# A change to a kernel

A Trainium2 kernel in raw Bass. Each change is traced through the code before it is run; then its result is given, and at the end why.

## The inputs

From the reference program:

~~~python
D_MODEL = 1024
BATCH = 1
SEQ = 256
DEPTH = 2
N_HEADS = 16
N_KV_GROUPS = 2
HEADS_PER_GROUP = N_HEADS // N_KV_GROUPS
HEAD_DIM = 64
N_KV_PARTS = 6
N_BRANCH = 3
L_CMP = 32
STRIDE_CMP = 16
L_SLC = 64
N_SEL = 16
WINDOW = 512
Q_CHUNK = 64
CONV_WIDTH = 31
FFN_HIDDEN = -(-(8 * D_MODEL) // (3 * 256)) * 256
EPS = 1e-6
NEG = -1e30
FORCE = 1e9
DEPTH_2 = 1
N_MEM = 256
D_MIX = D_MODEL
ML_HEADS = 4
ML_DH = D_MIX // 2 // ML_HEADS
ML_W = ML_HEADS * ML_DH
ML_CHUNK = 64
CONV_W = 4
FX_HEADS = 8
FX_DH = (D_MIX - ML_W) // FX_HEADS
FX_W = FX_HEADS * FX_DH
Q_BLOCK = 128
X_HEADS = 4
X_DH = D_MODEL // X_HEADS
D_FF = 4 * D_MODEL
IN_SIZES = (2 * ML_W, ML_W, ML_W, ML_HEADS, ML_HEADS, FX_W, FX_W, FX_W, FX_HEADS)
IN_COLS = 4 * ML_W + 2 * ML_HEADS + 3 * FX_W + FX_HEADS
_drawn_inputs = setup_inputs
def setup_inputs(seed=0):
    out = dict(first_inputs(seed))
    for name, value in second_inputs(seed + 1).items():
        if name != "x":
            out[name + "_2"] = value
    return out
def setup_inputs(seed=0):
    import zlib
    import numpy as np
    out = dict(_drawn_inputs(seed))
    spreads = {}
    factors = {'a_ln_b': 3.12,
     'cmp_pos_k': 8.0,
     'b_norm': 4.921,
     'ml_conv_b_2': 8.0,
     'ml_b_i_2': 64.0,
     'ml_b_f_2': 34.936,
     'fx_b_f_2': 26.168,
     'ln_x_2': 5.077,
     'ln_mem_2': 3.583}
    for name, (base, spread) in spreads.items():
        noise = np.random.default_rng([zlib.crc32(name.encode()), seed]).standard_normal(out[name].shape)
        drawn = base * np.exp(spread * noise) if base else spread * noise
        out[name] = __import__('jax').numpy.asarray(drawn.astype(out[name].dtype))
    for name, factor in factors.items():
        out[name] = (out[name] * factor).astype(out[name].dtype)
    return out
~~~

## The kernel

This version passes the check below. Parts that the changes do not touch are left out, as marked.

~~~python
from contextlib import ExitStack
import concourse.bass as bass
from concourse import mybir
F32 = mybir.dt.float32
F32R = mybir.dt.float32r
ACT = mybir.ActivationFunctionType
ALU = mybir.AluOpType
AX = mybir.AxisListType
P = 128
S, D = 256, 1024
TT = S // P
KT = D // P
EPS = 1e-6
NEG = -1e30
TAPS, TAPS2 = 31, 4
# ... lines 16 to 25 left out
SLOT = 2048
# ... lines 27 to 29 left out
VECS = [("a_norm", 8), ("a_pw1_b", 16), ("a_dw_b", 8), ("a_ln_g", 8), ("a_ln_b", 8),
        ("kv_norm", 8), ("b_norm", 8), ("ffn_norm", 16), ("final_norm", 8), ("ln1_2", 8),
        ("ml_conv_b_2", 8), ("ln_x_2", 8), ("ln_mem_2", 8), ("ln2_2", 8)]
CONV, FFN0, NSA, FFN1, MEM, MID, IN2, CROSS, FF, LAST = range(10)
def build_kernel(nc, a, out):
    col, n = {}, 0
    for name, rows in VECS:
        col[name] = n
# ... lines 38 to 40 left out
    with ctx:
# ... lines 42 to 45 left out
        def sem(name):
            return ctx.enter_context(nc.semaphore(name))
# ... lines 48 to 50 left out
        scaled = sb("scaled", [P, TT, D])
        xn_both = sb("xn", [P, 2, KT, S], F32R)
        xn = xn_both[:, 0, :, :], xn_both[:, 1, :, :]
# ... lines 54 to 56 left out
        PAD = TAPS - 1
# ... lines 58 to 64 left out
        ident = sb("ident", [P, P])
        ones = sb("ones", [P, P])
        mean_w = sb("mean_w", [P, P])
        vecT = sb("vecT", [P, P])
# ... lines 69 to 75 left out
        eps_col = sb("eps_col", [P, 1])
        posT = sb("posT", [P, 2, 32])
        soft = sb("soft", [P, 3, 800])
        softf = soft[:, :, :].rearrange("p a b -> p (a b)")
        pt = sb("pt", [P, 2, 1024])
        ptf = pt[:, :, :].rearrange("p a b -> p (a b)")
        ssq = sb("ssq", [P, 20])
        msq = sb("msq", [P, 20])
        root_diag = sb("root_diag", [P, TT, P])
        rstd = sb("rstd", [P, 20])
# ... lines 86 to 101 left out
        bank = [ctx.enter_context(nc.psum_tensor(f"bank{i}", [P, 512], F32)) for i in range(8)]
# ... lines 103 to 113 left out
        vecs = ptf[:, 0:P]
        taps = vf[0:TAPS + TAPS2, 0:D]
# ... lines 116 to 165 left out
        vecs_loaded = sem("vecs_loaded")
        taps_loaded = sem("taps_loaded")
        pos_loaded = sem("pos_loaded")
        vecs_loaded_pool = sem("vecs_loaded_pool")
# ... lines 170 to 191 left out
        consts_built = sem("consts_built")
        bias_built = sem("bias_built")
        h_ready = sem("h_ready")
        ss_ready = sem("ss_ready")
        ms_ready = sem("ms_ready")
        rstd_ready = sem("rstd_ready")
        root_diag_ready = sem("root_diag_ready")
# ... lines 199 to 203 left out
        turned = sem("turned")
        xn_ready = sem("xn_ready")
        acc_done = sem("acc_done")
        out_ready = sem("out_ready")
        pre_turned = sem("pre_turned")
        pre_copied = sem("pre_copied")
# ... lines 210 to 215 stand in the diff
        conv_out = sem("conv_out")
        bias_loaded = sem("bias_loaded")
        bias_added = sem("bias_added")
        tiles_summed = sem("tiles_summed")
        offset_ready = sem("offset_ready")
# ... lines 221 to 282 left out
        chunks, chunk_of, freed, is_split, used_cols = [], {}, [], [], []
        def chunk(stage, parts, by=None, to_split=True, cols=SLOT):
            chunk_of.setdefault(stage, []).append(len(chunks))
            used_cols.append(cols)
            chunks.append(parts)
            freed.append(by or (slots_used, 1 + sum(sm is slots_used for sm, _ in freed)))
            is_split.append(to_split)
        def kn(s, n, k=KT):
            return s[:, 0:k * n].rearrange("p (k n) -> p k n", n=n)
        def by_rows(w):
            return w.rearrange("(k p) n -> p k n", p=P)
        def wide(stage, w, start, width, by=None):
            chunk(stage, [(lambda s: kn(s, width), by_rows(w)[:, :, start:start + width])], by,
                  cols=KT * width)
        def pair(stage, w, start, other, by):
            chunk(stage, [(lambda s, b=b: kn(s, 256)[:, :, P * b:P * b + P], by_rows(w)[:, :, c:c + P])
                          for b, c in enumerate((start, other))], by)
        def half_rows(stage, w, start, by):
            for k in range(2):
                chunk(stage, [(lambda s: kn(s, 512, 4), by_rows(w)[:, 4 * k:4 * k + 4, start:start + 512])],
                      by if k else None)
        def tall(stage, w, k, acc, tiles):
            chunk(stage, [(lambda s: kn(s, D, 2), by_rows(w)[:, k:k + 2, :])],
                  (acc_done, acc) if k + 2 == tiles else None)
        def residual(stage, w, acc):
            for c in range(2):
# ... lines 309 to 316 stand in the diff
            for g in range(FC + 1):
                if g < FC:
                    for ft in (2 * g, 2 * g + 1):
                        pair(stage + "_in", w, P * ft, F + P * ft, (up_done, UP0[stage] + ft + 1))
                if g:
# ... lines 322 to 326 left out
        def phi_chunk(b, name):
            chunk("phi", [(lambda s, q=q: s[DH * q:DH * q + DH, 0:16 * DH].rearrange("p (m e) -> p m e", e=DH),
# ... lines 329 to 332 left out
        wide("gates", a["b_w_in"][0], D, 48, (q_done, 1))
# ... lines 334 to 347 left out
        chunk("rows", [(lambda s, n=n, m=m: kn(s, ROWS)[:, :, 32 * n:32 * n + m], by_rows(w_in2)[:, :, c0:c0 + m])
                       for n, (c0, m) in enumerate(((2048, 32), (2052, 32), (3592, 8)))], (in2_done, 12), cols=KT * ROWS)
# ... lines 350 to 370 left out
            def through(c):
                while at[0] <= min(c, len(chunks) - 1):
                    if is_split[at[0]]:
                        emit(at[0], nth[at[0]])
                    at[0] += 1
            return through
        stage_before = {FFN0: "pw2", NSA: "ffn0_out", FFN1: "b_out", MID: "ffn1_out", CROSS: "out2",
# ... lines 378 to 380 left out
        turning = [CONV, FFN0, NSA, FFN1, IN2, MEM, CROSS, FF]
        gains = {CONV: [("a_norm", 0)], FFN0: [("ffn_norm", 0)], NSA: [("kv_norm", 0), ("b_norm", 0)],
                 FFN1: [("ffn_norm", 8)], IN2: [("ln1_2", 0)], MEM: [("ln_mem_2", 0)],
                 CROSS: [("ln_x_2", 0)], FF: [("ln2_2", 0)]}
        xn_before, n = {}, 0
        for k in turning:
            xn_before[k] = n
            n += 4 * len(gains[k])
        h_order = [FFN0, NSA, FFN1, MID, IN2, CROSS, FF, LAST]
        residuals = [FFN0, NSA, FFN1, MID, CROSS, FF, LAST]
# ... lines 391 to 394 left out
        h_before, n = {}, 0
        for k in h_order:
            h_before[k] = n
            n += TT if k == IN2 else 2 * TT
        def h_part(k, t, c):
# ... lines 400 to 406 stand in the diff
            return 2 * t if k == FFN1 and c == 0 else 4 + 2 * t + c
        def tok(t):
            return slice(P * t, P * t + P)
        block = ctx.enter_context(nc.Block())
        vec_loads, tap_loads, pos_loads = [], [], []
        for name, rows in VECS:
            s = a[name]
# ... lines 414 to 425 stand in the diff
                sp.dma_start(h[:, t, :], a["x"][0].rearrange("(t p) n -> p t n", p=P)[:, t, :]
                             ).then_inc(x_loaded[t], 16)
            def shifted_copies(ft):
                n = CONV_PE.index(ft)
                slot = n % RING
                sp.wait_ge(u_stored[n], 16)
                if n == 0:
                    sp.wait_ge(quad_set, RING)
                if n >= RING:
                    sp.wait_ge(quad_done, n - RING + 1)
                for g in range(NQ):
                    w = SPAN - (g == NQ - 1)
# ... lines 438 to 444 stand in the diff
                if c == max(conv_at):
                    sp.wait_ge(quad_loaded[(len(CONV_PE) - 1) % RING], 16 * NQ * (len(CONV_PE) // RING))
                if c >= RAWS:
                    last = c - RAWS
                    if is_split[last]:
# ... lines 450 to 452 left out
                for place, src in parts:
                    sp.dma_start(place(raw[c % RAWS]), src).then_inc(raw_loaded[c % RAWS], 16)
            for t in range(TT):
                sp.wait_ge(out_ready, t + 1)
                sp.dma_start(out[0].rearrange("(t p) n -> p t n", p=P)[:, t, :],
                             scaled[:, t, :]).then_inc(out_stored, 16)
            sp.wait_ge(out_stored, 32)
        @block.gpsimd
        def _(pool):
            nc.gpsimd.memset(ident[:, :], 0.0).then_inc(pool_step, 1)
            nc.gpsimd.memset(nhalf[:, :], -0.5).then_inc(pool_step, 1)
            nc.gpsimd.memset(eps_col[:, :], EPS).then_inc(pool_step, 1)
            pool.wait_ge(pool_step, 3)
            nc.gpsimd.affine_select(out=ident[:, :], in_=ident[:, :], compare_op=ALU.not_equal, fill=1.0,
                                    base=0, pattern=[[-1, P]], channel_multiplier=1).then_inc(consts_built, 1)
            for dst, src in pool_loads:
                pool.dma_start(dst, src).then_inc(vecs_loaded_pool, 16)
            def root(k):
                for t in range(TT):
                    c = TT * k + t
# ... lines 473 to 482 stand in the diff
            nc.gpsimd.memset(valid[:, :], 1.0).then_inc(pool_step, 1)
            nc.gpsimd.memset(ones[:, :], 1.0).then_inc(pool_step, 1)
            nc.gpsimd.iota(dist8[:, 0:P], pattern=[[8, P]], base=0, channel_multiplier=-8,
                           allow_small_or_imprecise_dtypes=True).then_inc(pool_step, 1)
# ... lines 487 to 491 left out
            def mask(m, pattern, base, step):
                nc.gpsimd.affine_select(out=m, in_=m, compare_op=ALU.is_ge, fill=NEG, base=base,
                                        pattern=pattern, channel_multiplier=step).then_inc(consts_built, 1)
# ... lines 495 to 500 left out
            nc.gpsimd.affine_select(out=valid[:, :], in_=valid[:, :], compare_op=ALU.is_ge, fill=0.0,
                                    base=-31, pattern=[[0, 1]], channel_multiplier=1).then_inc(consts_built, 1)
            for n, ft in enumerate(CONV_PE):
                pool.wait_ge(glu_done, ft + 1)
                pool.dma_start(u_rows[ft], u[:, ft, :]).then_inc(u_stored[n], 16)
            root(FFN0)
            pool.wait_ge(h_ready, h_count(FFN0, 1))
            pool.wait_ge(consts_built, 9)
# ... lines 509 to 515 left out
            root(NSA)
# ... lines 517 to 521 left out
            for k in (FFN1, MEM, MID, IN2):
                root(k)
            pool.wait_ge(rstd_ready, TT * IN2 + TT)
            nc.gpsimd.tensor_tensor(rr[:, :], rstd[:, TT * MID:TT * MID + TT], rstd[:, TT * IN2:TT * IN2 + TT],
# ... lines 526 to 528 left out
                                    ALU.add).then_inc(ml_ms, 1)
            pool.wait_ge(ml_ms, 1)
            nc.gpsimd.tensor_tensor(den[:, 5, :], den[:, 4, :], nhalf[:, :], ALU.pow).then_inc(ml_rstd, 1)
            for k in (CROSS, FF, LAST):
                root(k)
# ... lines 534 to 541 stand in the diff
                if m >= SPLITS:
                    sc.wait_ge(*freed[of_split[m - SPLITS]])
                n = used_cols[c]
                nc.scalar.activation(split_slot[m % SPLITS][0][:, 0:n], raw[c % RAWS][:, 0:n],
                                     ACT.Copy).then_inc(split_hi, 1)
            through = splitter(split)
            def square(k, src, t, ready):
                sc.wait_ge(*ready)
                nc.scalar.activation(scaled[:, t, :], src[:, t, :], ACT.Square, scale=D ** -0.5,
                                     accum_out=ssq[:, TT * k + t:TT * k + t + 1]).then_inc(ss_ready, 1)
            def h_square(k, t):
                square(k, h, t, (h_ready, h_count(k, t)))
            def diagonals_of(k):
                before = diag_order.index(k) - 1
                if before >= 0:
                    last = diag_order[before]
                    sc.wait_ge(*((r_turned, r_order.index(last) + 1) if last in r_order else (turned, 4)))
                for t in range(TT):
                    if k == IN2:
                        sc.wait_ge(rr_ready, 1)
                        scale = rr[:, t:t + 1]
                    else:
                        sc.wait_ge(rstd_ready, TT * k + t + 1)
                        scale = rstd[:, TT * k + t:TT * k + t + 1]
                    nc.scalar.activation(root_diag[:, t, :], ident[:, :], ACT.Copy,
                                         scale=scale).then_inc(root_diag_ready, 1)
            def take_hi(k, which=0, ns=range(4)):
                name, off = gains[k][which]
                for n in ns:
                    if which == 0:
                        sc.wait_ge(turned, 4 * turning.index(k) + n + 1)
                    for kt in (2 * n, 2 * n + 1):
                        g = col[name] + off + kt
                        x = nc.scalar.activation(xn[0][:, kt, :], bank[n][:, S * (kt % 2):S * (kt % 2) + S], ACT.Copy,
                                                 scale=vecT[:, g:g + 1])
                    x.then_inc(xn_hi, 1)
            def boundary(k):
                last = last_before(added[k])
                through(last + (2 if k in (NSA, IN2) else 1))
                take_hi(k, ns=(0, 1))
                through(last + 2)
                h_square(added[k], 0)
# ... lines 584 to 594 stand in the diff
                sc.dma_start(dst, src).then_inc(pos_loaded, 16)
            sc.wait_ge(pre_copied, 1)
            take_hi(CONV)
            def conv_evac(n):
                ft = CONV_PE[n]
                sc.wait_ge(quad_done, n + 1)
                nc.scalar.activation(v[:, ft, :], bank[4 + n % 4][:, 0:S], ACT.Identity,
                                     bias=vecT[:, col["a_dw_b"] + ft:col["a_dw_b"] + ft + 1]
                                     ).then_inc(conv_out, 1)
            def square_about_pivot(j):
                sc.wait_ge(centred, j + 1)
                part = u[:, SQUARES[j], PAD:PAD + S]
                nc.scalar.activation(part, part, ACT.Square).then_inc(squared, 1)
            def small_loads():
                for b, name in enumerate(("phi_k_w2", "phi_v_w2")):
                    sc.dma_start(phi2[:, b, :], a[name]).then_inc(small_loaded, 16)
                sc.dma_start(gain_row[:, :], a["a_pw2_b"].broadcast_to([P, D])).then_inc(bias_loaded, 16)
                sc.wait_ge(pads_zero, 1)
                for b, (name, m) in enumerate((("fx_b_f_2", FXH), ("ml_b_f_2", MLH), ("ml_b_i_2", MLH))):
# ... lines 614 to 620 stand in the diff
                    small_loads()
# ... lines 622 to 628 stand in the diff
            nc.scalar.activation(msq[:, 18:19], eps_col[:, :], ACT.Sqrt)
            conv_evac(3)
            square_about_pivot(0)
            conv_evac(4)
            square_about_pivot(1)
            square_about_pivot(2)
            for t in range(TT):
                sc.wait_ge(quad_done, 6 + t)
                nc.scalar.activation(v[:, 7, tok(t)], bank[LAST_BANK[t]][:, tok(t)], ACT.Identity,
                                     bias=vecT[:, col["a_dw_b"] + 7:col["a_dw_b"] + 8]).then_inc(conv_out, 1)
            for t in range(TT):
                sc.wait_ge(centred, 4 + t)
                part = u[:, 7, PAD + P * t:PAD + P * t + P]
                nc.scalar.activation(part, part, ACT.Square).then_inc(squared, 1)
            sc.wait_ge(offset_ready, 1)
            nc.scalar.activation(offset, offset, ACT.Square).then_inc(offset_squared, 1)
            sc.wait_ge(var_ready, 1)
            nc.scalar.activation(ln_rstd, ln_rstd, ACT.Sqrt, bias=eps_col[:, :]).then_inc(std_ready, 1)
            nc.scalar.activation(msq[:, 17:18], eps_col[:, :], ACT.Silu)
            for t in range(TT):
                for ft in range(KT):
# ... lines 650 to 652 left out
                    nc.scalar.activation(v[:, ft, tok(t)], v[:, ft, tok(t)], ACT.Silu,
                                         bias=vecT[:, col["a_ln_b"] + ft:col["a_ln_b"] + ft + 1],
                                         scale=vecT[:, col["a_ln_g"] + ft:col["a_ln_g"] + ft + 1]
                                         ).then_inc(silu_ready, 1)
                    if first or ft % 2:
                        part = (slice(None), slice(ft if first else ft - 1, ft + 1), tok(t))
                        sc.wait_ge(silu_ready, n + 1)
                        nc.scalar.activation(xn[0][part], v[part], ACT.Copy).then_inc(silu_hi, 1)
            def ffn_act(which, between=None):
                stage = f"ffn{which}"
                def copy_gate(ft):
                    b = slice(S * (ft % 4), S * (ft % 4) + S)
                    sc.wait_ge(first_tile, WIDE0[stage] // 2 + ft + 1)
                    nc.scalar.activation(softf[:, b], bank[2 * (ft % 2)][:, 0:S], ACT.Copy).then_inc(half_copied, 1)
                def copy_up(ft):
                    b = slice(S * (ft % 4), S * (ft % 4) + S)
                    sc.wait_ge(up_done, UP0[stage] + ft + 1)
# ... lines 670 to 672 left out
                def silu(ft):
                    b = slice(S * (ft % 4), S * (ft % 4) + S)
                    sc.wait_ge(gate_scaled, FT * which + ft + 1)
                    nc.scalar.activation(softf[:, b], softf[:, b], ACT.Silu).then_inc(gate_act, 1)
                def hidden_hi(ft):
                    b = slice(S * (ft % 4), S * (ft % 4) + S)
                    sc.wait_ge(glu_done, UP0[stage] + ft + 1)
# ... lines 680 to 704 left out
            def nsa_exp(i):
                s = scores_of(i)
                sc.wait_ge(shifted, i + 1)
                for n, piece in enumerate(NSA_PIECES):
                    x = nc.scalar.activation(s[:, piece], s[:, piece], ACT.Exp, scale=-1.0,
                                             bias=nmax[:, i % 2, n:n + 1], accum_out=rsum[:, i % 2, n:n + 1])
# ... lines 711 to 760 left out
            def out_hi(pv, dst, src):
                sc.wait_ge(pv_done, pv)
                nc.scalar.activation(dst, src, ACT.Copy).then_inc(o_hi, 1)
# ... lines 764 to 780 left out
            sc.dma_start(gain_row[:, :], a["final_norm"].rearrange("(a n) -> a n", a=1)
                         .broadcast_to([P, D])).then_inc(gains_loaded, 16)
# ... lines 783 to 792 left out
            sc.dma_start(gain_row[:, :], a["ln_f_2"].rearrange("(a n) -> a n", a=1)
                         .broadcast_to([P, D])).then_inc(last_gain_loaded, 16)
# ... lines 795 to 826 left out
            def mlstm_exp(i):
# ... lines 828 to 830 left out
                nc.scalar.activation(w[:, S:3 * P], w[:, S:3 * P], ACT.Exp,
                                     bias=rcol[:, 1, i:i + 1]).then_inc(ml_exp, 1)
# ... lines 833 to 838 left out
            def fx_exp(i):
# ... lines 840 to 843 left out
                nc.scalar.activation(s[:, P:3 * P], s[:, P:3 * P], ACT.Exp, scale=-1.0,
                                     bias=nmax[:, i % 2, 1:2],
# ... lines 846 to 859 left out
            nc.scalar.activation(mlsq, num[:, :, 0:MLD], ACT.Square).then_inc(act_link, 1)
# ... lines 861 to 913 left out
            for g in range(D_FF // S):
                through(chunk_of["ff_in"][g] + 2)
                n = UP0["ff"] + g
                sc.wait_ge(up_done, n + 1)
# ... lines 918 to 923 left out
                sc.wait_ge(glu_done, n + 1)
# ... lines 925 to 932 left out
        def _(ve):
            links = [0]
            def link(x):
                links[0] += 1
                x.then_inc(dve_link, 1)
                ve.wait_ge(dve_link, links[0])
# ... lines 939 to 945 left out
            def take(k, which=0, ns=range(4)):
                name, off = gains[k][which]
                for n in ns:
                    ve.wait_ge(xn_hi, xn_before[k] + 4 * which + n + 1)
                    for kt in (2 * n, 2 * n + 1):
                        g = col[name] + off + kt
                        x = nc.vector.scalar_tensor_tensor(
                            out=xn[1][:, kt, :], in0=bank[n][:, S * (kt % 2):S * (kt % 2) + S],
                            scalar=vecT[:, g:g + 1], in1=xn[0][:, kt, :].bitcast(F32),
                            op0=ALU.mult, op1=ALU.subtract)
                    x.then_inc(xn_ready, 1)
            def add(k, t, c, scale=None):
                ve.wait_ge(acc_done, 4 * residuals.index(k) + ends(k).index((t, c)) + 1)
# ... lines 959 to 965 left out
            def boundary(k, of=None):
                a = added[k]
                last, scale = last_before(a), None
                if of is None:
# ... lines 970 to 972 left out
                    take(k, ns=(0, 1))
# ... lines 974 to 976 left out
                else:
                    scale = rstd[:, TT * of:TT * of + TT]
# ... lines 979 to 982 left out
                    take(k, ns=(0, 1))
                    add(a, 1, 1, scale)
                take(k, ns=(2, 3))
                through(last + 3)
            def copy_rows(k):
                ve.wait_ge(r_turned, r_order.index(k) + 1)
                link(nc.vector.tensor_copy(rows_r, bank[7][:, 0:S]))
            def by_rows_r(dst, src, f):
                return nc.vector.tensor_tensor(dst, src, rows_r.unsqueeze(1).broadcast_to([P, f, S]), ALU.mult)
            nc.vector.memset(gate_bias[:, :], 0.0).then_inc(pads_zero, 1)
# ... lines 993 to 1007 stand in the diff
                    out=u[:, ft, PAD:PAD + S], in0=bank[ft % 4][:, 0:S], scalar=vecT[:, b:b + 1],
# ... lines 1009 to 1014 stand in the diff
            ve.wait_ge(pre_copied, 2)
            for g in range(NQ):
                q = slice(QUAD * g, QUAD * g + QUAD)
                x = nc.vector.tensor_copy(quad_one[q, :], ident[q, q])
            link(x)
            ve.wait_ge(quad_taps_turned, 1)
            link(nc.vector.tensor_copy(quad_taps[:, :, :, :].rearrange("p a f j -> p (a f j)"),
                                       bank[7][:, 0:NQ * KT * ROUNDS]))
            link(nc.vector.memset(quad_taps[P - QUAD:P, :, :, ROUNDS - 1:ROUNDS], 0.0))
# ... lines 1024 to 1040 left out
            ve.wait_ge(glu_done, 2)
            taps_done, tap_done = 0, {}
            for j in range(TAPS):
                if j in glu_at:
                    glu_pw1(glu_at[j])
                    quad_weights(glu_at[j] - 2)
                    if glu_at[j] == 3:
                        ve.wait_ge(pre_turned, 3)
                        nc.vector.tensor_copy(posT[:, :, :].rearrange("p b l -> p (b l)"),
                                              bank[6][:, 0:64]).then_inc(pre_copied, 1)
# ... lines 1051 to 1056 left out
                for ft in CONV_DVE:
                    tap, dst, src = tapT[:, ft, j:j + 1], v[:, ft, :], u[:, ft, j:j + S]
                    b = col["a_dw_b"] + ft
                    if j == 0:
                        ve.wait_ge(glu_done, ft + 1)
# ... lines 1062 to 1118 left out
            def silu_low(g, t):
                tiles = [slice(2 * g, 2 * g + 2)] if g or t else [slice(0, 1), slice(1, 2)]
                for fts in tiles:
                    part = (slice(None), fts, tok(t))
                    ve.wait_ge(silu_hi, NORMED[t][fts.stop - 1])
                    less_hi(xn[1][part], v[part], xn[0][part]).then_inc(silu_lo, 1)
# ... lines 1125 to 1149 left out
            def scale_memory():
                for t in range(TT):
                    ve.wait_ge(rstd_ready, TT * MEM + t + 1)
                    nc.vector.tensor_scalar(memraw[:, t, :], memraw[:, t, :], rstd[:, TT * MEM + t:TT * MEM + t + 1],
                                            None, ALU.mult).then_inc(mem_scaled, 1)
            def glu(which, between=None):
# ... lines 1156 to 1166 left out
                def hidden(ft):
# ... lines 1168 to 1170 left out
                    nc.vector.tensor_tensor(ptf[:, b], ptf[:, b], softf[:, b], ALU.mult).then_inc(glu_done, 1)
# ... lines 1172 to 1221 left out
            for t in range(TT):
                nc.vector.tensor_scalar(vtok[:, t, :, :].rearrange("p b c -> p (b c)"), bank[6][:, S * t:S * t + S],
                                        rstd[:, TT * NSA + t:TT * NSA + t + 1], None, ALU.mult).then_inc(kv_dve, 1)
# ... lines 1225 to 1230 left out
            ve.wait_ge(consts_built, 9)
# ... lines 1232 to 1237 left out
            def nsa_shift(i):
# ... lines 1239 to 1242 left out
                for n, piece in enumerate(NSA_PIECES):
                    t, branch = n // 2, n % 2
                    if t == 0:
                        src, bias = bank[i % 2][:, piece], biases[:, i, 0:P]
                    else:
                        src, bias = bank[2 + i % 2][:, S * branch:S * branch + S], biases[:, i, P:3 * P]
# ... lines 1249 to 1252 left out
            def nsa_inverse(i):
                ve.wait_ge(exp_done, i + 1)
                nc.vector.reciprocal(rcol[:, i % 2, 0:4], rsum[:, i % 2, 0:4]).then_inc(inverse_ready, 1)
# ... lines 1256 to 1269 left out
            def nsa_out(ft):
                ve.wait_ge(o_hi, ft + 1)
                less_hi(xn[1][:, ft, :], bank[6 + ft % 2][:, 0:S], xn[0][:, ft, :]).then_inc(o_ready, 1)
# ... lines 1273 to 1326 left out
            ve.wait_ge(turned, 4 * turning.index(IN2) + 4)
            for t in range(TT):
                ve.wait_ge(rstd_ready, TT * MID + t + 1)
# ... lines 1330 to 1335 left out
            for group in range(2):
# ... lines 1337 to 1347 left out
                for j in range(TAPS2):
                    for f in range(4):
                        ft = 4 * group + f
                        src = u[:, ft, PAD - TAPS2 + 1 + j:PAD - TAPS2 + 1 + j + S]
# ... lines 1352 to 1439 left out
            def ml_shifted(i):
                ve.wait_ge(ml_score, i + 1)
                ve.wait_ge(consts_built, 9)
# ... lines 1443 to 1516 left out
            for i in range(FXH):
# ... lines 1518 to 1522 left out
                if i == FXH - 1:
                    for t in range(TT):
                        ve.wait_ge(o_hi, HEADS // 2 + FXH // 2 + t)
                        less_hi(xn[1][:, 0:MLH, tok(t)], bank[2 * t][:, :].rearrange("p (h c) -> p h c", h=MLH),
                                xn[0][:, 0:MLH, tok(t)]).then_inc(ml_ready, 1)
# ... lines 1528 to 1538 left out
            ve.wait_ge(rstd_ready, TT * CROSS + TT)
            nc.vector.tensor_scalar(rx[:, :], rstd[:, TT * CROSS:TT * CROSS + TT], XSCALE, None, ALU.mult).then_inc(rx_ready, 1)
# ... lines 1541 to 1548 left out
            def x_out(i):
                ve.wait_ge(o_hi, HEADS // 2 + FXH // 2 + TT + i + 1)
                less_hi(xn[1][:, 2 * i:2 * i + 2, :].rearrange("p f t -> p (f t)"), bank[i][:, :],
                        xn[0][:, 2 * i:2 * i + 2, :].rearrange("p f t -> p (f t)")).then_inc(o_ready, 1)
# ... lines 1553 to 1567 left out
            ve.wait_ge(rstd_ready, TT * FF + TT)
            root_ff = rstd[:, TT * FF:TT * FF + TT]
            nc.vector.tensor_tensor(r2[:, :], root_ff, root_ff, ALU.mult)
            for g in range(D_FF // S):
# ... lines 1572 to 1583 left out
                x.then_inc(glu_done, 1)
                f = (slice(None), slice(2 * (g % 2), 2 * (g % 2) + 2))
# ... lines 1586 to 1592 left out
            for t in range(TT):
                ve.wait_ge(rstd_ready, TT * LAST + t + 1)
                nc.vector.scalar_tensor_tensor(out=scaled[:, t, :], in0=h[:, t, :],
                                               scalar=rstd[:, TT * LAST + t:TT * LAST + t + 1], in1=gain_row[:, :],
                                               op0=ALU.mult, op1=ALU.mult).then_inc(out_ready, 1)
        @block.tensor
        def _(te):
            mm = nc.tensor.matmul
            turn_of = [0]
            def weights(stage, n, k, unsplit=False):
                c = chunk_of[stage][n]
                assert c == turn_of[0]
                turn_of[0] += 1
                if not is_split[c]:
                    te.wait_ge(raw_loaded[c % RAWS], loads_through(c))
                    return c, raw[c % RAWS]
                te.wait_ge(*lo_count(c))
                return c, [kn(s, used_cols[c] // k, k) for s in split_slot[nth[c] % SPLITS]]
            def used(c, x):
                x.then_inc(freed[c][0], 1)
            def mm3(dst, left, right, start, stop):
                mm(dst, left[0], right[0], start=start, stop=False)
                mm(dst, left[0], right[1], start=False, stop=False)
                return mm(dst, left[1], right[0], start=False, stop=stop)
# ... lines 1617 to 1633 stand in the diff
                    for kt in range(KT):
                        x = nc.tensor.transpose(bank[kt // 2][:, S * (kt % 2) + P * t:S * (kt % 2) + P * t + P],
                                                memraw[:, t, P * kt:P * kt + P], ident[:, :])
                        if t == TT - 1 and kt % 2:
                            x.then_inc(turned, 1)
            def turn_half(k, half):
                for t in range(TT):
                    te.wait_ge(h_ready, h_part(added[k], t, half))
                    for kt in range(4 * half, 4 * half + 4):
                        x = nc.tensor.transpose(bank[kt // 2][:, S * (kt % 2) + P * t:S * (kt % 2) + P * t + P],
                                                h[:, t, P * kt:P * kt + P], ident[:, :])
                        if t == TT - 1 and kt % 2:
                            x.then_inc(turned, 1)
            def scale_rows(k):
                te.wait_ge(root_diag_ready, TT * diag_order.index(k) + TT)
                for t in range(TT):
                    x = mm(bank[7][:, P * t:P * t + P], ones[:, :], root_diag[:, t, :], start=True, stop=True)
                x.then_inc(r_turned, 1)
            def first_pair(k, stage, b):
                c, w = weights(stage, 0, KT)
                for half in range(2):
                    for j in range(2):
                        for kt in range(4 * half, 4 * half + 4):
                            if j == 0 and kt % 2 == 0:
                                te.wait_ge(xn_ready, xn_before[k] + kt // 2 + 1)
                            x = mm3(bank[(b, 7)[j]][:, S * j:S * j + S], part(w, ALL, kt, slice(P * j, P * j + P)),
                                    part(xn, ALL, kt, ALL), kt == 0, kt == KT - 1)
                        if half == j == 0:
                            turn_half(k, 1)
                used(c, x)
            def features(dst, w, c0, ready=None):
                for kt in range(KT):
                    if ready is not None and kt % 2 == 0:
                        te.wait_ge(xn_ready, ready + kt // 2 + 1)
# ... lines 1668 to 1670 left out
            def both_halves(b, w, c0, kts=range(KT), ready=None):
                whole = bank[b][:, :].rearrange("p (e t) -> p e t", e=2)
                for kt in kts:
                    if ready is not None and kt % 2 == 0:
                        te.wait_ge(xn_ready, ready + kt // 2 + 1)
# ... lines 1676 to 1689 left out
            def first_wide_pair(k, stage):
# ... lines 1691 to 1694 left out
                both_halves(0, w, 0, range(4, KT), xn_before[k]).then_inc(first_tile, 1)
                used(c, both_halves(1, w, P, range(4, KT)))
            def tokens(dst, w, cols, t, k0=0, k1=KT, ready=None, left=None):
                for kt in range(k0, k1):
                    if ready:
                        te.wait_ge(*ready(kt))
# ... lines 1701 to 1704 left out
            def feature_pair(stage, n, b, before=None, ready=None):
                c, w = weights(stage, n, KT)
                if before:
                    te.wait_ge(*before)
                for j in range(2):
                    x = features(bank[b][:, S * j:S * j + S], w, P * j, ready if j == 0 else None)
                used(c, x)
# ... lines 1712 to 1720 left out
            def first_quarter(t, c, w):
                te.wait_ge(shifted, HEADS)
                x = tokens(bank[acc_bank(FFN1, t, 0)][:, :], w, ALL, t, 0, 4, ready=lambda kt: (o_ready, kt + 1))
                if t:
                    used(c, x)
            def residual_product(stage, following, ready=None, heads_in=None):
                for col_half in range(2):
                    for half in range(2):
                        if stage == "b_out" and col_half == half == 0:
                            continue
                        c, w = weights(stage, 2 * col_half + half, 4)
                        for t in range(TT):
                            dst = bank[acc_bank(following, t, col_half)][:, :]
                            x = tokens(dst, w, ALL, t, 4 * half, 4 * half + 4,
                                       ready=ready if col_half == 0 and t == 0 else None,
# ... lines 1736 to 1738 left out
                        if half == 0:
                            used(c, x)
                            if col_half:
                                turn_half(following, 0)
            def down(stage, g, count, ready, following):
                c, w = weights(stage, g, 2)
                te.wait_ge(ffa_ready, ready)
                for t, half in ends(added.get(following, LAST)):
                    if following and 2 * g + 2 == count and t == half == 1:
                        turn_half(following, 0)
                    for q in range(2):
                        kt = 2 * g + q
                        x = mm3(bank[4 + 2 * t + half][:, :], part(ffa, ALL, kt % 4, tok(t)),
                                part(w, ALL, q, slice(512 * half, 512 * half + 512)),
                                kt == 0, kt == count - 1)
                    if kt == count - 1:
                        x.then_inc(acc_done, 1)
# ... lines 1756 to 1767 stand in the diff
                    x = nc.tensor.transpose(bank[5][:, m * k:m * k + m], taps[:, P * k:P * k + P], ident[0:m, 0:m])
                x.then_inc(pre_turned, 1)
            def turn_positions():
                te.wait_ge(pos_loaded, 16 * len(pos_loads))
                for b in range(2):
                    x = nc.tensor.transpose(bank[6][:, 32 * b:32 * b + 32], pos[:, P * b:P * b + P], ident[0:32, 0:32])
                x.then_inc(pre_turned, 1)
            def turn_quads():
                te.wait_ge(pre_copied, 2)
                for q in range(NQ):
                    for g in range(NQ):
                        x = mm(bank[7][QUAD * g:QUAD * g + QUAD, KT * ROUNDS * q:KT * ROUNDS * q + KT * ROUNDS],
                               ident[:, QUAD * q:QUAD * q + QUAD], tapT[:, :, g:g + 4 * ROUNDS:4],
                               start=True, stop=True)
                x.then_inc(quad_taps_turned, 1)
            def conv(n):
                slot = n % RING
                te.wait_ge(quad_built, n + 1)
                if n == 2:
                    te.wait_ge(pre_copied, 3)
                te.wait_ge(quad_loaded[slot], 16 * NQ * (n // RING + 1))
                if n >= 4:
                    te.wait_ge(conv_out, n - 3)
                for j in range(ROUNDS):
                    for q in range(NQ):
                        x = mm(bank[4 + n % 4][QUAD * q:QUAD * q + QUAD, 0:S], quad_w[:, slot, q, j, :],
# ... lines 1794 to 1801 stand in the diff
                    turn_quads()
                if ft == 2:
                    turn_positions()
                if 4 <= ft < 7:
                    conv(ft - 4)
            def sum_over(b, tile, start, stop):
                return mm(bank[b][:, 0:S], mean_w[:, :], tile, start=start, stop=stop)
            te.wait_ge(consts_built, 9)
            te.wait_ge(glu_done, 5)
# ... lines 1811 to 1816 left out
            te.wait_ge(glu_done, KT)
# ... lines 1818 to 1823 left out
            for t in range(TT):
                for j in range(ROUNDS):
                    for q in range(NQ):
                        at = 4 * j + P * t
                        x = mm(bank[LAST_BANK[t]][QUAD * q:QUAD * q + QUAD, tok(t)], quad_w[:, 5 % RING, q, j, :],
# ... lines 1829 to 1919 left out
            te.wait_ge(xn_ready, xn_before[NSA] + 8)
# ... lines 1921 to 1969 left out
            def nsa_pv(p):
# ... lines 1971 to 1987 left out
                mm(bank[6 + p % 2][:, 0:S], cmp_v[j, g, :], cmp_t[j, g, :], start=False, stop=True).then_inc(pv_done, 2)
# ... lines 1989 to 2035 left out
            def mlstm_score(i):
# ... lines 2037 to 2041 left out
                mm(s[:, S:3 * P], v[:, 4 + i, P:S], v[:, i, P:S], start=True, stop=True).then_inc(ml_score, 1)
            def mlstm_pv(i):
# ... lines 2044 to 2049 left out
                mm(dst[:, MLV:2 * MLV], p[:, S:3 * P], mlv[:, 1, i, :], start=False, stop=True).then_inc(ml_num, 1)
# ... lines 2051 to 2209 left out
~~~

## The check

Each version is built for the chip and then run in the instruction-level simulator with its race detector on. The run must end, and the outputs must be finite and agree with the reference within bounds. A version can fail by a data race, a semaphore race, a deadlock, NaN or inf, wrong values, a read of memory that it has not written, or a refusal by the build. The simulator fills memory that was never written with NaN and refuses most reads of bytes that still belong to an earlier tile.

## Change 1, to the kernel above

~~~diff
--- before.py
+++ after.py
@@ -210,6 +210,8 @@
         up_done = sem("up_done")
         gate_act = sem("gate_act")
         first_tile = sem("first_tile")
+        x_scaled = sem("x_scaled")
+        first_root = sem("first_root")
         half_copied = sem("half_copied")
         bank_taken = sem("bank_taken")
         glu_done = sem("glu_done")
@@ -309,8 +311,13 @@
                 half_rows(stage, w, 512 * c, (acc_done, acc + 2 * c + 2))
         UP0 = {"pw1": 0, "ffn0": KT, "ffn1": KT + FT, "ff": KT + 2 * FT}
         WIDE0 = {"ffn0": 0, "ffn1": 2 * FT}
-        for c in range(KT):
+        for k in range(2):
+            chunk("pw1_first", [(lambda s, b=b: kn(s, 256, 4)[:, :, P * b:P * b + P],
+                                 by_rows(a["a_pw1_w"][0])[:, 4 * k:4 * k + 4, D * b:D * b + P]) for b in range(2)],
+                  (up_done, 1) if k else None, cols=1024)
+        for c in range(1, KT):
             pair("pw1", a["a_pw1_w"][0], P * c, D + P * c, (up_done, c + 1))
+        pw1_chunks = chunk_of["pw1_first"][1:] + chunk_of["pw1"]
         residual("pw2", a["a_pw2_w"][0], 0)
         def ffn_chunks(which, acc):
             stage, w, down = f"ffn{which}", a["ffn_w_in"][which], a["ffn_w_out"][which]
@@ -400,7 +407,7 @@
             return h_before[k] + ends(k).index((t, c)) + 1
         def h_count(k, t):
             return h_before[k] + t + 1 if k == IN2 else h_part(k, t, 1)
-        diag_order = [CONV, FFN0, NSA, FFN1, IN2]
+        diag_order = [FFN0, NSA, FFN1, IN2]
         r_order = [FFN0, NSA, FFN1, IN2]
         added = {FFN0: FFN0, NSA: NSA, FFN1: FFN1, IN2: MID, CROSS: CROSS, FF: FF}
         def acc_bank(k, t, c):
@@ -414,12 +421,14 @@
             vec_loads.append((vecs[col[name]:col[name] + rows, :],
                               s.rearrange("(k p) -> k p", p=P) if len(s.shape) == 1 else
                               s.rearrange("a (k p) -> (a k) p", p=P)))
-        tap_loads.append((taps[0:TAPS, :], a["a_dw_w"][0]))
+        for rows in (slice(0, 16), slice(16, TAPS)):
+            tap_loads.append((taps[rows, :], a["a_dw_w"][0][rows, :]))
         tap_loads.append((taps[TAPS:TAPS + TAPS2, :], a["ml_conv_w_2"][0]))
         for b, name in enumerate(("cmp_pos_k", "cmp_pos_v")):
             for g in range(2):
                 pos_loads.append((pos[:, P * b + DH * g:P * b + DH * g + DH], a[name]))
         pool_loads, act_loads = vec_loads[0:3], vec_loads[3:]
+        FIRST_VECS = sum(rows for _, rows in VECS[0:3])
         @block.sync
         def _(sp):
             for t in range(TT):
@@ -438,7 +447,7 @@
                     sp.dma_start(quad_u[QUAD * g:QUAD * g + QUAD, slot, :, 0:w],
                                  u_rows[ft].rearrange("(a c) x -> c a x", c=QUAD)[:, :, g:g + w]
                                  ).then_inc(quad_loaded[slot], 16)
-            conv_at = {8: [2], 9: [3], 10: [4], 11: [5], 12: [6, 7]}
+            conv_at = {9: [2], 10: [3], 11: [4], 12: [5], 13: [6, 7]}
             for c, parts in enumerate(chunks):
                 for ft in conv_at.get(c, []):
                     shifted_copies(ft)
@@ -473,10 +482,9 @@
                     pool.wait_ge(ss_ready, c + 1)
                     nc.gpsimd.tensor_scalar(msq[:, c:c + 1], ssq[:, c:c + 1], EPS, None,
                                             ALU.add).then_inc(ms_ready, 1)
-                    pool.wait_ge(ms_ready, c + 1)
+                    pool.wait_ge(ms_ready, c + 1 - TT)
                     nc.gpsimd.tensor_tensor(rstd[:, c:c + 1], msq[:, c:c + 1], nhalf[:, 0:1],
                                             ALU.pow).then_inc(rstd_ready, 1)
-            root(CONV)
             nc.gpsimd.memset(mean_w[:, :], 1.0 / D).then_inc(pool_step, 1)
             nc.gpsimd.memset(causal[:, :], 0.0).then_inc(pool_step, 1)
             nc.gpsimd.memset(causalT[:, :], 0.0).then_inc(pool_step, 1)
@@ -534,8 +542,8 @@
         @block.scalar
         def _(sc):
             sc.wait_ge(pool_step, 3)
-            nc.scalar.activation(msq[:, 19:20], eps_col[:, :], ACT.Square)
-            for dst, src in act_loads:
+            nc.scalar.activation(msq[:, 19:20], eps_col[:, :], ACT.Sqrt)
+            for dst, src in act_loads[0:6]:
                 sc.dma_start(dst, src).then_inc(vecs_loaded, 16)
             def split(c, m):
                 sc.wait_ge(raw_loaded[c % RAWS], loads_through(c))
@@ -584,11 +592,15 @@
                 take_hi(k, ns=(2, 3))
                 h_square(added[k], 1)
                 through(last + 3)
-            sc.wait_ge(consts_built, 1)
             for t in range(TT):
                 square(CONV, h, t, (x_loaded[t], 16))
-            diagonals_of(CONV)
+                sc.wait_ge(ss_ready, TT * CONV + t + 1)
+                nc.scalar.activation(msq[:, TT * CONV + t:TT * CONV + t + 1], ssq[:, TT * CONV + t:TT * CONV + t + 1],
+                                     ACT.Sqrt, bias=eps_col[:, :]).then_inc(first_root, 1)
             through(0)
+            for dst, src in act_loads[6:]:
+                sc.dma_start(dst, src).then_inc(vecs_loaded, 16)
+            through(1)
             for dst, src in tap_loads:
                 sc.dma_start(dst, src).then_inc(taps_loaded, 16)
             for dst, src in pos_loads:
@@ -614,7 +626,7 @@
                     sc.dma_start(gate_bias[0:m, b:b + 1], a[name].rearrange("a n -> n a")).then_inc(small_loaded, 16)
                 sc.dma_start(gain_ml[:, :], a["ml_norm_2"].broadcast_to([P, MLH * MLD])).then_inc(gains_loaded, 16)
             for ft in range(KT):
-                through(chunk_of["pw1"][ft] + 2)
+                through(pw1_chunks[ft] + 2)
                 if ft >= 5:
                     conv_evac(ft - 5)
                 if ft == KT - 1:
@@ -622,7 +634,8 @@
                 sc.wait_ge(up_done, ft + 1)
                 if ft >= 4:
                     sc.wait_ge(glu_done, ft - 3)
-                nc.scalar.activation(softf[:, S * (ft % 4):S * (ft % 4) + S], bank[ft % 4][:, S:2 * S], ACT.Sigmoid,
+                nc.scalar.activation(softf[:, S * (ft % 4):S * (ft % 4) + S],
+                                     bank[ft % 4 if ft else 7][:, S:2 * S], ACT.Sigmoid,
                                      bias=vecT[:, col["a_pw1_b"] + 8 + ft:col["a_pw1_b"] + 9 + ft]
                                      ).then_inc(gate_act, 1)
             through(chunk_of["pw2"][2])
@@ -993,15 +1006,22 @@
             nc.vector.memset(u[:, :, 0:PAD], 0.0).then_inc(pads_zero, 1)
             for r in range(RING):
                 nc.vector.memset(quad_u[P - QUAD:P, r, :, SPAN - 1:SPAN], 0.0).then_inc(quad_set, 1)
+            for t in range(TT):
+                ve.wait_ge(first_root, t + 1)
+                nc.vector.reciprocal(rstd[:, TT * CONV + t:TT * CONV + t + 1],
+                                     msq[:, TT * CONV + t:TT * CONV + t + 1]).then_inc(rstd_ready, 1)
+                ve.wait_ge(rstd_ready, TT * CONV + t + 1)
+                nc.vector.tensor_scalar(scaled[:, t, :], h[:, t, :], rstd[:, TT * CONV + t:TT * CONV + t + 1], None,
+                                        ALU.mult).then_inc(x_scaled, 1)
             ve.wait_ge(pre_turned, 1)
-            nc.vector.tensor_copy(vecT[:, :], bank[4][:, 0:P]).then_inc(pre_copied, 1)
+            nc.vector.tensor_copy(vecT[:, 0:FIRST_VECS], bank[4][:, 0:FIRST_VECS]).then_inc(pre_copied, 1)
             ve.wait_ge(pre_copied, 1)
             through(0)
-            take(CONV)
-            both = vecT[:, col["ln1_2"]:col["ln1_2"] + KT]
-            nc.vector.tensor_tensor(both, both, vecT[:, col["final_norm"]:col["final_norm"] + KT], ALU.mult)
+            take(CONV, ns=(0, 1))
+            through(1)
+            take(CONV, ns=(2, 3))
             def glu_pw1(ft):
-                through(chunk_of["pw1"][ft] + 2)
+                through(pw1_chunks[ft] + 2)
                 ve.wait_ge(gate_act, ft + 1)
                 b = col["a_pw1_b"] + ft
                 nc.vector.scalar_tensor_tensor(
@@ -1009,6 +1029,9 @@
                     in1=softf[:, S * (ft % 4):S * (ft % 4) + S], op0=ALU.add, op1=ALU.mult).then_inc(glu_done, 1)
             glu_pw1(0)
             ve.wait_ge(pre_turned, 2)
+            link(nc.vector.tensor_copy(vecT[:, FIRST_VECS:P], bank[4][:, FIRST_VECS:P]))
+            both = vecT[:, col["ln1_2"]:col["ln1_2"] + KT]
+            nc.vector.tensor_tensor(both, both, vecT[:, col["final_norm"]:col["final_norm"] + KT], ALU.mult)
             nc.vector.tensor_copy(tapT[:, :, :].rearrange("p k c -> p (k c)"),
                                   bank[5][:, 0:KT * (TAPS + TAPS2)]).then_inc(pre_copied, 1)
             glu_pw1(1)
@@ -1617,17 +1640,6 @@
             def part(pair, *index):
                 return [x[index] for x in pair]
             ALL = slice(None)
-            def turn(k, src=h, between=None):
-                idx = turning.index(k)
-                for t in range(TT):
-                    if t and between:
-                        between()
-                    te.wait_ge(root_diag_ready, TT * diag_order.index(k) + t + 1)
-                    for kt in range(KT):
-                        x = mm(bank[kt // 2][:, S * (kt % 2) + P * t:S * (kt % 2) + P * t + P],
-                               src[:, t, P * kt:P * kt + P], root_diag[:, t, :], start=True, stop=True)
-                        if t == TT - 1 and kt % 2:
-                            x.then_inc(turned, 1)
             def turn_memory():
                 for t in range(TT):
                     te.wait_ge(mem_scaled, t + 1)
@@ -1756,12 +1768,33 @@
                 if 2 * g + 2 < count:
                     used(c, x)
             te.wait_ge(consts_built, 1)
-            def turn_vecs():
+            def turn_first_vecs():
+                te.wait_ge(vecs_loaded_pool, 16 * len(pool_loads))
+                nc.tensor.transpose(bank[4][:, 0:FIRST_VECS], vecs[0:FIRST_VECS, :],
+                                    ident[0:FIRST_VECS, 0:FIRST_VECS]).then_inc(pre_turned, 1)
+            def turn_rows(src, ready, between=None):
+                for t in range(TT):
+                    if t and between:
+                        between()
+                    te.wait_ge(ready, t + 1)
+                    for kt in range(KT):
+                        x = nc.tensor.transpose(bank[kt // 2][:, S * (kt % 2) + P * t:S * (kt % 2) + P * t + P],
+                                                src[:, t, P * kt:P * kt + P], ident[:, :])
+                        if t == TT - 1 and kt % 2:
+                            x.then_inc(turned, 1)
+            turn_rows(scaled, x_scaled, turn_first_vecs)
+            for half in range(2):
+                c, w = weights("pw1_first", half, 4)
+                for j in range(2):
+                    for kt in range(4 * half, 4 * half + 4):
+                        if j == 0 and kt % 2 == 0:
+                            te.wait_ge(xn_ready, xn_before[CONV] + kt // 2 + 1)
+                        x = mm3(bank[(0, 7)[j]][:, S * j:S * j + S], part(w, ALL, kt % 4, slice(P * j, P * j + P)),
+                                part(xn, ALL, kt, ALL), kt == 0, kt == KT - 1)
+                used(c, x)
+            def turn_taps():
                 te.wait_ge(vecs_loaded, 16 * len(act_loads))
-                te.wait_ge(vecs_loaded_pool, 16 * len(pool_loads))
-                nc.tensor.transpose(bank[4][:, 0:P], vecs, ident[:, :]).then_inc(pre_turned, 1)
-            turn(CONV, between=turn_vecs)
-            def turn_taps():
+                nc.tensor.transpose(bank[4][:, 0:P], vecs, ident[:, :])
                 te.wait_ge(taps_loaded, 16 * len(tap_loads))
                 m = TAPS + TAPS2
                 for k in range(KT):
@@ -1794,8 +1827,8 @@
                                quad_u[:, slot, q, 4 * j:4 * j + S], start=j == 0, stop=j == ROUNDS - 1)
                 x.then_inc(quad_done, 1)
             for ft in range(KT):
-                feature_pair("pw1", ft, ft % 4, (glu_done, ft - 3) if ft >= 4 else None,
-                             xn_before[CONV] if ft == 0 else None)
+                if ft:
+                    feature_pair("pw1", ft - 1, ft % 4, (glu_done, ft - 3) if ft >= 4 else None)
                 if ft == 0:
                     turn_taps()
                 if ft == 1:
~~~

### Trace

1. Hunks, in order.
- Semaphores `x_scaled` and `first_root` are added.
- pw1 pair 0 becomes two `pw1_first` chunks of 1024 columns. `pw1` keeps pairs 1 to 7, and `pw1_chunks` lists them.
- `diag_order` loses CONV.
- Taps load in two pieces, and `FIRST_VECS` is added.
- `conv_at` keys move up by one.
- Pool loses `root(CONV)`, and its `ms_ready` wait drops by TT.
- ACT: the dummy op becomes Sqrt, act loads split 6 and 5, a Sqrt into `msq` is added, and the `consts_built` wait and `diagonals_of(CONV)` go.
- ACT: `through` uses `pw1_chunks`, and the sigmoid of ft 0 reads bank 7.
- DVE: reciprocal into `rstd`, product into `scaled`, `vecT` copied in two parts, and split takes.
- PE: `turn` is removed. `turn_first_vecs`, `turn_rows`, the `pw1_first` products and a longer `turn_taps` are added.

2. Chunk numbering. `pw1_first` is 0 and 1, `pw1` is 2 to 8, and pw2 starts at 9. `pw1_chunks` = [1,2,...,8]. PE calls `weights("pw1_first", 0)` and `1`, then `weights("pw1", ft-1)` for ft 1 to 7, so `assert c == turn_of[0]` sees 0,1,2..8. The sources are evaluated inside the list comprehension while k is current, and the lambda binds b, so no late binding arises. `used_cols[c] // k` = 1024/4 = 256 matches `kn(s, 256, 4)`.

3. Freed counts. Chunk 0 gets (slots_used, 1), and PE raises `slots_used` after half 0. Chunk 1 gets (up_done, 1), and `used` raises `up_done` to 1 after half 1. Pair c waits for c+1. ft=1 raises it to 2 and ft=7 to 8. The sigmoid's `up_done, ft + 1` agrees. Later `slots_used` targets come from the running sum, so the extra one is absorbed.

4. Can `through(pw1_chunks[0] + 2)` = through(3) hang ACT? It may wait for chunk 0 or 1 to be freed, depending on the unseen SPLITS. ACT has by then issued all of `take_hi(CONV)`. DVE does take (0,1), through(1) and take (2,3) before its own through(3). PE then has everything it needs for both halves. For ft=7 it is through(10), and freeing chunk 8 (the case SPLITS=2) is `up_done` 8, independent of the ft=7 sigmoid. No cycle.

5. SP order. Before chunk 9, `shifted_copies(2)` needs `glu_done` 3, which needs through(5). Before chunk 13, copies of 6 and 7 need `glu_done` 8, hence through(10), and ACT's later `through(chunk_of["pw2"][2])` needs chunk 11. All lie below 13, and each key moved with its chunk.

6. First root. ACT squares h[:,t] into `scaled` with `accum_out` ssq, waits `ss_ready` t+1, and takes Sqrt with bias eps_col. The memset of eps_col is covered by `sc.wait_ge(pool_step, 3)`. `first_root` t+1 lets DVE take the reciprocal, then DVE waits its own `rstd_ready` t+1 before using it as a scalar. That closes the stale-scalar hazard the Trainium skill describes in the VectorE page on the DRAIN. Does the DVE write to `scaled` meet ACT's Square write? The Square raised `ss_ready`, which ACT awaited before `first_root`, so they are ordered. The load of h reaches DVE through the same chain.

7. Shared counters. `ss_ready` still has 2 from CONV. `rstd_ready` now has 2 from DVE, then Pool's. Pool's FFN0 increment waits `ss_ready` 3, far behind the DVE ones, so the mix of incrementers cannot satisfy a wait early. `ms_ready`: FFN0 t=0 has c=2 and waits 1; IN2 t=1 has c=13 and waits 12, with ten from FFN0 to MID and two of its own; LAST t=1 has c=19 and waits 18. Calls run k = 1 to 9 in order, matching.

8. Vectors. The first three lists total 8+16+8 = 32 rows. PE waits 16*3, then transposes rows 0:32 with a 32x32 identity into bank 4 columns 0:32. No unloaded partition is read. take_hi uses columns 0 to 7, pw1 biases 8 to 23 and a_dw_b 24 to 31, all inside the first copy.

9. Does the second transpose into bank 4 race with the first copy? DVE waits `pre_copied` 1 before take, and PE has waited `xn_ready` 4 before `turn_taps`. Ordered. That transpose waits 16*11 on `vecs_loaded`, and ACT issues 6 and 5. It carries no increment; the taps transposes after it raise `pre_turned` to 2. The TensorE page says matmuls complete in program order, so DVE's read of bank 4 is covered. `link` completes the copy before `both` reads it. ACT's concurrent reads of vecT are in columns below 32, and the DVE write is 32:128.

10. Turning x. `turn_rows` waits `x_scaled` t+1 and writes banks 0 to 3, raising `turned` four times at t=1. PE waits `consts_built` 1 first. Does PE's `turn_first_vecs` wait block anything? It depends only on Pool loads, issued after ident. DVE finishes both `x_scaled` before awaiting `pre_turned`. No cycle.

11. pw1_first banks. The j=0 product goes to bank 0 columns 0:256 after `xn_ready` 1, by which time ACT and DVE have both read bank 0. j=1 goes to bank 7 columns 256:512. Each has its own start at kt 0, no other group opens in either bank before half 1, and stop is at kt 7. The separate banks matter: with both groups open in one bank on the same quadrants, the second's start would clear the first's written bits, as the PSUM page warns. The GLU reads bank 0 and the sigmoid bank 7, matching.

12. Bank 7 reuse: `turn_quads` writes it after `pre_copied` 2, which DVE raises after `glu_pw1(0)` waited `gate_act` 1. The sigmoid read is complete. Bank 4 reuse by conv(0) comes behind the same count and `quad_built`.

13. Removed waits. ACT's first use of ident is now `diagonals_of(FFN0)`, long after it waited `turned`, which PE raised behind `consts_built` 1. With CONV gone, `before` = -1 skips the wait, and no earlier reader of root_diag is printed. `scale_rows` uses `diag_order.index`, so its counts shift with it. Whether a left-out line calls `turn` cannot be seen; the printed FFN0, NSA, FFN1 and MEM paths use `turn_half` or `turn_memory`.

14. Reuse of `scaled` by the next Square: ACT has waited `turned`, so the PE reads are over. h is next written by DVE, after its own multiply.

15. Values. Transposing h*rstd equals the former product with the diagonal. Sqrt plus reciprocal replaces pow; the measured Sqrt error of tens of ULP is uniform per token and small.

16. Weighing. No fault was found on the printed lines. The riskiest new access is the ft=0 gate in bank 7, closed by `ve.wait_ge(gate_act, ft + 1)` ahead of `pre_copied` 2. What remains is left-out code that might depend on chunk numbers or on `turn`. The forecast is that the version passes.

Verdict before the run: it passes the check (chance of passing: 85 in 100).

### Result

The version passed the check. It also gave the right result on a Trainium2 chip.

## Why change 1 passed

A near version deadlocked:

~~~text
DeadlockException: Deadlock detected!
simulate(): machine quiescent with 26 timeline(s) still parked — deadlock:
  core 0 I-141: parked on SemWait { wait: SyncWait { sync_type: semaphore, id: 105, ant_name: Some("split_lo"), wait_mode: sem_ge_imm, wait_value: Some(17), wait_reg: None }, receive_overhead_ns: 0 }
  core 0 I-2618: parked on SemWait { wait: SyncWait { sync_type: semaphore, id: 165, ant_name: Some("half_copied"), wait_mode: sem_ge_imm, wait_value: Some(1), wait_reg: None }, receive_overhead_ns: 7 }
[cut]
~~~

From that version to this one:

~~~diff
--- before.py
+++ after.py
@@ -483,5 +483,5 @@
                     nc.gpsimd.tensor_scalar(msq[:, c:c + 1], ssq[:, c:c + 1], EPS, None,
                                             ALU.add).then_inc(ms_ready, 1)
-                    pool.wait_ge(ms_ready, c + 1)
+                    pool.wait_ge(ms_ready, c + 1 - TT)
                     nc.gpsimd.tensor_tensor(rstd[:, c:c + 1], msq[:, c:c + 1], nhalf[:, 0:1],
                                             ALU.pow).then_inc(rstd_ready, 1)
~~~

The easiest place to break is the shared `root(k)` loop. With `root(CONV)` gone, Pool no longer adds the first two increments to `ms_ready`, while the column `c = TT * k + t` still counts CONV. The first call left is FFN0 at t=0, where c = 2. Pool adds one increment, so `ms_ready` is 1.

The near version then waits for `c + 1` = 3. Pool is the only printed incrementer, and its next increment comes after that wait, so 3 is never reached. `pool.wait_ge(ms_ready, c + 1 - TT)` asks for 1. The offset stays right to the end: LAST at t=1 has c = 19, waits 18, and nine calls of two have been made.

Without it, `rstd_ready` stays at DVE's 2, and ACT's `diagonals_of(FFN0)` waits for 3. The near run's message prints parked waits on `split_lo` 17 and `half_copied` 1. They are likely downstream of ACT stopping. The Pool wait itself is not in the uncut lines, but the one-line difference ties the deadlock to it.

The deciding rule comes from the code: a wait target must count only increments that are still issued. `rstd_ready` needed no shift, because DVE's reciprocals supply its first two.

The trace in hindsight. The forecast was right. Step 7 decided it: it recounted the `ms_ready` targets 1, 12 and 18 against the increments left, and saw that DVE now supplies the first two of `rstd_ready`. Step 4 left SPLITS open, and step 13 left open whether a left-out line calls `turn`; the result settles both for this version. Step 15's claim that the Sqrt error is small enough is borne out by the check and by the chip run.

To carry over. When one call of a helper that both increments and waits on a counter is removed, recount every later wait target for each semaphore in it, since one may gain another producer while its neighbour needs an offset.
